# A change to a kernel

A Trainium2 kernel in raw Bass. Each change is traced through the code before it is run; then its result is given, and at the end why.

## The inputs

From the reference program:

~~~python
D_MODEL = 1024
BATCH = 1
SEQ = 1024
DEPTH = 1
CHUNK = 64
D_MIX = D_MODEL
D_A = D_MIX // 2
H_A = 4
C_A = D_A // H_A
MIX_BLOCK = 128
D_B = D_MIX - D_A
HEAD_DIM = 64
H_B = D_B // HEAD_DIM
KV_B = 2
GQA = H_B // KV_B
WINDOW = 128
WIN_CHUNKS = WINDOW // CHUNK
N_BUCKETS = 32
MAX_DISTANCE = 128
IN_WIDTH = 2 * D_A + D_B + 2 * KV_B * HEAD_DIM
D_FF = -(-8 * D_MODEL // (3 * 256)) * 256
EPS = 1e-6
NEG = -1e30
kernel_name = "hybrid_sgu_swa_sink_t5_trunk"
_drawn_inputs = setup_inputs
def setup_inputs(seed: int = 0) -> dict:
    key = jax.random.key(seed)
    ks = jax.random.split(key, 18)
    f32 = jnp.float32
    nrm = lambda k, shape, s: jax.random.normal(k, shape, f32) * s
    return {
        "x": nrm(ks[0], (BATCH, SEQ, D_MODEL), 1.0),
        "mix_norm_g": 1.0 + nrm(ks[1], (DEPTH, D_MODEL), 0.05),
        "w_in": nrm(ks[2], (DEPTH, D_MODEL, IN_WIDTH), D_MODEL ** -0.5),
        "sgu_ln_g": 1.0 + nrm(ks[3], (DEPTH, D_A), 0.05),
        "sgu_ln_b": nrm(ks[4], (DEPTH, D_A), 0.02),
        "sgu_w": nrm(ks[5], (DEPTH, H_A, MIX_BLOCK, MIX_BLOCK), MIX_BLOCK ** -0.5),
        "sgu_b": 1.0 + nrm(ks[6], (DEPTH, H_A, MIX_BLOCK), 0.1),
        "sinks": nrm(ks[7], (DEPTH, H_B), 0.5),
        "rel_bias": nrm(ks[8], (N_BUCKETS, H_B), 0.5),
        "group_norm_g": 1.0 + nrm(ks[9], (DEPTH, D_MIX), 0.05),
        "w_out": nrm(ks[10], (DEPTH, D_MIX, D_MODEL), D_MIX ** -0.5),
        "ffn_norm_g": 1.0 + nrm(ks[11], (DEPTH, D_MODEL), 0.05),
        "w_gate": nrm(ks[12], (DEPTH, D_MODEL, D_FF), D_MODEL ** -0.5),
        "w_up": nrm(ks[13], (DEPTH, D_MODEL, D_FF), D_MODEL ** -0.5),
        "w_down": nrm(ks[14], (DEPTH, D_FF, D_MODEL), D_FF ** -0.5),
        "final_norm_g": 1.0 + nrm(ks[15], (D_MODEL,), 0.05),
    }
def setup_inputs(seed=0):
    import zlib
    import numpy as np
    out = dict(_drawn_inputs(seed))
    spreads = {}
    factors = {'sgu_ln_g': 11.454, 'sgu_ln_b': 27.865, 'sinks': 46.696, 'sgu_b': 3.105}
    for name, (base, spread) in spreads.items():
        noise = np.random.default_rng([zlib.crc32(name.encode()), seed]).standard_normal(out[name].shape)
        drawn = base * np.exp(spread * noise) if base else spread * noise
        out[name] = __import__('jax').numpy.asarray(drawn.astype(out[name].dtype))
    for name, factor in factors.items():
        out[name] = (out[name] * factor).astype(out[name].dtype)
    return out
~~~

## The kernel

This version passes the check below. Parts that the changes do not touch are left out, as marked.

~~~python
import concourse.bass as bass
from concourse import mybir
from contextlib import ExitStack
def bucket_runs(chunk, window, n_buckets, max_distance):
    nb = n_buckets // 2
    exact = nb // 2
    assert max_distance == exact * 2 ** ((nb - exact) // 2)
    def bucket(rel):
        n = abs(rel)
        far = n if n < exact else min(exact + (n * n // (exact * exact)).bit_length() - 1, nb - 1)
        return (nb if rel > 0 else 0) + far
    runs = []
    for at, rel in enumerate(range(1 - window, chunk)):
        if runs and runs[-1][0] == bucket(rel):
            runs[-1][2] = at + 1
        else:
            runs.append([bucket(rel), at, at + 1])
    return runs
def hybrid_trunk_layer(nc, x, xT, mix_gT, w_in, sgu_ln_g, sgu_ln_b, sgu_w, sgu_b, sinks, rel_bias,
                       group_norm_g, w_out, ffn_norm_g, w_gate, w_up, w_down, final_norm_g, out):
    F32, F32R = mybir.dt.float32, mybir.dt.float32r
    ALU, ACT, AX = mybir.AluOpType, mybir.ActivationFunctionType, mybir.AxisListType
    P = 128
    ROWS, D = x.shape
    T = ROWS // P
    K = D // P
    DA = sgu_ln_g.shape[0]
    HA = sgu_w.shape[0]
    NBUCK, HB = rel_bias.shape
    DH = (D - DA) // HB
    KV = 2
    G = HB // KV
    CH = 64
    NCH = ROWS // CH
    WIN = 2 * CH
    KW = CH + P
    FT = w_gate.shape[1] // P
    IT = FT // 2
    HALF = ROWS // 2
    EPS, NEG = 1e-6, -1e30
    SCALE = DH ** -0.5
    C = 512
    HT = T // 2
    assert T == 8 and K == 8 and HA == 4 and G == 4 and D == 2 * C and DA == C
    BASE = -(-(nc.sbuf_usable_end - nc.sbuf_bytes_remaining) // 64) * 64
    def at(name, kb, shape, dtype=F32):
        n = 4
        for s in shape[1:]:
            n *= s
        offset = BASE + int(kb * 1024)
        assert offset + n <= nc.sbuf_usable_end, name
        return nc.alloc_sbuf_tensor_at(name, shape, dtype, offset=offset)
# ... lines 53 to 73 left out
    NV = K + 2 * HA
# ... lines 75 to 78 left out
    S = at("S", 8, [P, KV, 2, 2, WIN])
# ... lines 80 to 91 left out
    QT = HT
# ... lines 93 to 97 left out
    COMBO_RAW = {"T1": T14_raw[:, :, 0], "T4": T14_raw[:, :, 1], "T2": T23_raw[:, :, 0], "T3": T23_raw[:, :, 1], "B22": B22_raw[:]}
    COMBO_LO = {"T1": T14_lo[:, :, 0], "T4": T14_lo[:, :, 1], "T2": T23_lo[:, :, 0], "T3": T23_lo[:, :, 1], "B22": B22_lo[:]}
    COMBO_HI = {n: at(n + "_hi", a, [P, QT, 4, P], F32R)[:] for n, a in (("T2", 8), ("T1", 16), ("T3", 32), ("T4", 40), ("B22", 48))}
    COMBO_HI.update(B11=B11[:, :, 0], B21=B21[:, :, 0])
    COMBO_LO.update(B11=B11[:, :, 1], B21=B21[:, :, 1])
    LO_AT = {"P1": (168, 172), "P2": (176, 180), "P3": (184, 186), "P4": (88, 92), "P5": (72, 76), "P6": (64, 68), "P7": (80, 84)}
    HI_AT = {"P1": (170, 174), "P2": (178, 182), "P3": (202, 204), "P4": (90, 94), "P5": (74, 78), "P6": (66, 70), "P7": (82, 86)}
# ... lines 105 to 114 left out
    WQ = C // 2
    wd = at("wd", 162, [P, 4, WQ])
    SLOTS_AT = (128, 136, 144, 152, 64, 72, 80, 112, 120, 88, 96, 104)
    NSLOT = len(SLOTS_AT)
# ... lines 119 to 124 left out
    Y = at("Y", 32, [P, T, D])
# ... lines 126 to 128 left out
    def cols(n):
        c0[0] += n
        assert c0[0] <= 256
        return small[:, c0[0] - n:c0[0]]
# ... lines 133 to 137 left out
    ssqB, msB, rB = cols(T), cols(T), cols(T)
# ... lines 139 to 145 left out
    bias_dram = nc.dram_tensor("bias_by_offset", [CH, HB, KW], F32, kind="Internal")
    x2_dram = nc.dram_tensor("x2_rows", [T, P, D], F32, kind="Internal")
    a_dram = {n: nc.dram_tensor(f"act_{n}", [IT, P, C], F32, kind="Internal") for n in ("A11", "A12", "A22", "S1", "S2", "S3", "S4")}
    wT_dram = nc.dram_tensor("w_down_T", [IT, 4, P, C], F32, kind="Internal")
# ... lines 150 to 157 left out
    COL = {"k": 2 * DA + HB * DH, "v": 2 * DA + HB * DH + KV * DH}
    ITEMS = ["k", "v", "u0", "u1", "u2", "u3", "A0", "A1", "A2", "q0", "A3", "q1", "q2", "q3"]
    SLOT = {"k": 0, "v": 1, "u0": 2, "u1": 3, "u2": 0, "u3": 1, "q0": 2, "q1": 3, "q2": 0, "q3": 1}
    UNITS = [(c, h) for c in ("k", "v", "u0", "u1", "u2", "u3") for h in range(2)]
    UNITS += [(f"q{t}", h) for h in range(2) for t in range(G)]
    FREE = {"u2": 2, "u3": 4, "q0": 6, "q1": 8, "q2": 10, "q3": 12}
    NI, NU0, NQ0, NQ1 = len(ITEMS), 4, 12, 16
    NU = len(UNITS)
    PR = ("P1", "P2", "P6", "P5", "P7", "P3", "P4")
    OPENS = ("P1", "P2", "P5")
    ROWS_OF = {"P1": "B11", "P2": "B21", "P3": "B22", "P4": "T4", "P5": "T1", "P6": "T2", "P7": "T3"}
    IDX = {(p, m): 2 * n + m for n, p in enumerate(PR) for m in range(2)}
    NP = 2 * len(PR)
    PREP = [[("P1", 0), ("P1", 1), ("P2", 0), ("P6", 0), ("P2", 1), ("P6", 1)] + [(p, m) for p in ("P5", "P4", "P7", "P3") for m in range(2)]]
    PREP += [[(p, m) for p in ("P1", "P2", "P6", "P4", "P5", "P7", "P3") for m in range(2)]] * (IT - 1)
    SUMS = [[(n, m) for n in order for m in range(2)] for order in [("S1", "S2", "S4", "S3")] + [("S1", "S2", "S3", "S4")] * (IT - 1)]
    WD_AT = [[0]] + [[2 * i - 1, 2 * i] for i in range(1, IT - 1)] + [[2 * IT - 3, 2 * IT - 2, 2 * IT - 1]]
    OUT = [(0, 0), (0, 1)] + [u for r in range(T - 1) for u in ((r + 1, 0), (r + 1, 1), (r, 2), (r, 3))] + [(T - 1, 2), (T - 1, 3)]
    def out_at(r, n):
        return OUT.index((r, n)) + 1
    H2_BANK = {(r, kh): 7 for r in range(T) for kh in range(2)}
    H2_BANK.update({(T - 2, 1): 2, (T - 1, 0): 0, (T - 1, 1): 1})
    COMBOS = ("T1", "T3", "B22", "T4")
    BANK_A = ((3, 4), (2, 7))
    BANK_B, BANK_C = (5, 6), (0, 1)
    DOWN_BANK = {"P1": (2, 7, 5, 6), "P2": (3, 4, 0, 1)}
    DOWN_BANK.update(P6=DOWN_BANK["P1"], P7=DOWN_BANK["P1"], P4=DOWN_BANK["P1"], P5=DOWN_BANK["P2"], P3=DOWN_BANK["P2"])
    DOWN_A = {"P1": "A11", "P2": "A12", "P3": "S4", "P4": "A22", "P5": "S1", "P6": "S2", "P7": "S3"}
    DOWN_T = {"P5": 1, "P6": 3, "P7": 0, "P4": 2}
    DOWN_W = {"P1": (0, 0), "P2": (1, 0), "P3": (1, 1)}
    DOWN_Y = {"P1": (0, 0), "P2": (0, 0), "P6": (0, 1), "P5": (HT, 1), "P7": (HT, 1), "P3": (0, 1), "P4": (HT, 0)}
    STEPS = [(p, j) for p in PR for j in range(IT)]
    NSTEP = len(STEPS)
    AHEAD = 5
    def bank(i, p, m):
        return BANK_A[i % 2][m] if p in ("P1", "P6", "P7", "P4") else BANK_B[m] if p == "P2" else BANK_C[m]
    def summed_at(i, n, m):
        return 8 * i + SUMS[i].index((n, m)) + 1
    def split_at(i, p, m):
        return NP * i + PREP[i].index((p, m)) + 1
    def done_at(i, p, m):
        return NP * i + IDX[p, m] + 1
    WARM = 15
    ROOT_BANK, MIX_BANK = (2, 7), (3, 6)
    STORES = [[slice(0, D)]] * (T - 1) + [[slice(0, C), slice(C, D)]]
    with ExitStack() as ctx:
        ps = ctx.enter_context(nc.psum_tensor("ps", [P, 8, C], F32))
        def sem(name):
            return ctx.enter_context(nc.semaphore(name))
# ... lines 207 to 216 left out
        LOADED = [16 if k == 0 else 32 for k in range(K)]
# ... lines 218 to 229 left out
        p_T, pT_ready, pv_done, ybraw_ready, yb_hi_ready, yb_ready, yb_squared, yb_summed, yb_halved, yb_T, yb_totalled, msB_ready, rB_ready = (
            sem(n) for n in ("p_T", "pT_ready", "pv_done", "ybraw_ready", "yb_hi_ready", "yb_ready", "yb_squared", "yb_summed", "yb_halved", "yb_T", "yb_totalled",
                             "msB_ready", "rB_ready"))
# ... lines 233 to 253 left out
        def _(sp):
            def x_load(r):
                if r >= 4:
                    sp.wait_ge(x_sq, r - 3)
                sp.dma_start(xs[r % 4][:], xt[r]).then_inc(x_in[r % 4], 16)
            def xT_load(h, k):
                if h:
                    sp.wait_ge(hT_hi_ready, k + 1)
                sp.dma_start(hT_raw[h][:, k, :], xT[h, k]).then_inc(block_in[k], 16)
# ... lines 263 to 278 left out
            for k in range(K):
                sp.dma_start(wv_raw[k // 2][:, k % 2, :], w_in_k[:, k, DA:2 * DA]).then_inc(block_in[k] if k else wv0_in, 16)
                xT_load(0, k)
            sp.dma_start(rel_rep[:].rearrange("p b h -> p (b h)"),
                         rel_bias.rearrange("b h -> (b h)").partition_broadcast(CH)).then_inc(rel_in, 16)
            sp.dma_start(vecs[0:HA, :], group_norm_g[0:DA].rearrange("(k p) -> k p", p=P)).then_inc(setup_in, 16)
            sp.dma_start(vecs[HA:K, :].rearrange("t (g d) -> t g d", g=KV),
                         group_norm_g[DA:D].rearrange("(g t d) -> t g d", g=KV, t=G)).then_inc(setup_in, 16)
            sp.dma_start(vecs[K:K + HA, :], sgu_ln_g.rearrange("(k p) -> k p", p=P)).then_inc(setup_in, 16)
            sp.dma_start(vecs[K + HA:NV, :], sgu_ln_b.rearrange("(k p) -> k p", p=P)).then_inc(setup_in, 16)
# ... lines 289 to 388 left out
            def wd_load(n):
                i, q = n // 2, n % 2
                if n:
                    sp.wait_ge(wd_out, 16 * n)
                for f in range(2):
                    src = w_down_f[2 * i + f].rearrange("p (h n) -> p h n", h=2)[:, :, q * WQ:(q + 1) * WQ]
                    sp.dma_start(wd[:, 2 * f:2 * f + 2, :], src).then_inc(wd_in, 16)
            def wd_store(n):
                i, q = n // 2, n % 2
                sp.wait_ge(wd_summed, 4 * n + 4)
                dst = wT_dram.ap()[i].rearrange("t p n -> p t n")[:, :, q * WQ:(q + 1) * WQ]
                sp.dma_start(dst, wd[:]).then_inc(wd_out, 16)
            def step_load(s):
                p, j = STEPS[s]
                n = s % NSLOT
                if s >= NSLOT:
                    sp.wait_ge(step_done, s - NSLOT + 1)
                sp.dma_start(ra[n][:], a_dram[DOWN_A[p]].ap()[j]).then_inc(step_in[n], 16)
                if p in DOWN_W:
                    f, h = DOWN_W[p]
                    src = w_down_f[2 * j + f][:, h * C:(h + 1) * C]
                else:
                    src = wT_dram.ap()[j, DOWN_T[p]]
                sp.dma_start(rb[n][:], src).then_inc(step_in[n], 16)
# ... lines 413 to 481 left out
        def _(pool):
# ... lines 483 to 485 left out
            nc.gpsimd.affine_select(out=ident[:], in_=ident[:], compare_op=ALU.not_equal, fill=1.0, base=0,
                                    pattern=[[-1, P]], channel_multiplier=1).then_inc(ident_ready, 1)
            def root(src, ms, dst, n, mse, done, value):
                nc.gpsimd.tensor_scalar(ms, src, 1.0 / n, EPS, ALU.mult, ALU.add).then_inc(mse, 1)
                pool.wait_ge(mse, value)
                nc.gpsimd.tensor_tensor(dst, ms, minus_half[:, 0:dst.shape[1]], ALU.pow).then_inc(done, 1)
            def x_roots(h):
                cs = slice(HT * h, HT * h + HT)
                pool.wait_ge(x_sq, HT * h + HT)
                root(ssq_x[:, cs], ms_x[:, cs], rstd_x[:, cs], D, x_mse, x_rstd, h + 1)
            def v_root(r):
                pool.wait_ge(v_stats, r + 1)
                nc.gpsimd.tensor_scalar(ms_v[:, r:r + 1], mv_v[:, 2 * r + 1:2 * r + 2], EPS, None, ALU.add).then_inc(v_mse, 1)
                pool.wait_ge(v_mse, r + 1)
                nc.gpsimd.tensor_tensor(rstd_v[:, r:r + 1], ms_v[:, r:r + 1], minus_half[:, 0:1], ALU.pow).then_inc(v_rstd, 1)
# ... lines 501 to 519 left out
            def w_sum(i, n, m):
                sub = nc.gpsimd.tensor_tensor
                if n == "S1":
                    pool.wait_ge(A2_in[m], 32 * (i + 1))
                    if i:
                        pool.wait_ge(prod_done, done_at(i - 1, "P5", m))
                    sub(w_r["P5", m][:], A21s[m][:], A22s[m][:], ALU.add).then_inc(w_summed, 1)
                elif n == "S2":
                    if i:
# ... lines 529 to 538 left out
                else:
                    pool.wait_ge(A12_in[m], 16 * (i + 2))
                    if i:
                        pool.wait_ge(prod_done, done_at(i - 1, "P3", m))
                    pool.wait_ge(w_summed, summed_at(i, "S2", m))
                    sub(w_r["P3", m][:], w_r["P2", m][:], w_r["P6", m][:], ALU.subtract).then_inc(w_summed, 1)
            def yb_sums(r):
                pool.wait_ge(yb_squared, r + 1)
                nc.gpsimd.tensor_tensor(yb_sq[:, 0:2], yb_sq[:, 0:2], yb_sq[:, 2:4], ALU.add).then_inc(yb_halved, 1)
                pool.wait_ge(yb_halved, r + 1)
                if r:
                    pool.wait_ge(yb_T, r)
                nc.gpsimd.tensor_tensor(yb_sum4[:], yb_sq[:, 0], yb_sq[:, 1], ALU.add).then_inc(yb_summed, 1)
            yb_sums(0)
            for r in range(T):
                pool.wait_ge(yb_totalled, r + 1)
                root(ssqB[:, r:r + 1], msB[:, r:r + 1], rB[:, r:r + 1], DA, msB_ready, rB_ready, r + 1)
                if r == T - 1:
                    pool.wait_ge(out_done, out_at(T - 1, 1))
                    for n, m in SUMS[0][:2]:
                        w_sum(0, n, m)
                if r >= 1:
                    pool.wait_ge(x2_sq, r)
                    root(ssq2[:, r - 1:r], ms2[:, r - 1:r], rstd2[:, r - 1:r], D, ms2_ready, rstd2_ready, r)
                if r + 1 < T:
                    yb_sums(r + 1)
            for n, m in SUMS[0][2:5]:
                w_sum(0, n, m)
            def wd_sums(q):
                n = 4 * q
                pool.wait_ge(wd_in, 32 * (q + 1))
                for d, x, y in ((1, 1, 0), (3, 3, 1), (2, 2, 3), (0, 3, 0)):
                    nc.gpsimd.tensor_tensor(wd[:, d, :], wd[:, x, :], wd[:, y, :], ALU.subtract).then_inc(wd_summed, 1)
                    n += 1
                    pool.wait_ge(wd_summed, n)
            def a_sums(i):
                pool.wait_ge(a_ready, 4 * i + 3)
                if i:
                    pool.wait_ge(A12_S_out, 80 * i)
                nc.gpsimd.tensor_tensor(Q1[:], U2[:], U5[:], ALU.add).then_inc(a_summed, 1)
                if i:
                    pool.wait_ge(A12_S_out, 80 * i)
# ... lines 581 to 588 left out
            pool.wait_ge(x2_sq, T)
            root(ssq2[:, T - 1:T], ms2[:, T - 1:T], rstd2[:, T - 1:T], D, ms2_ready, rstd2_ready, T)
            w_sum(0, *SUMS[0][5])
            pool.wait_ge(x2n_ready, T)
# ... lines 593 to 609 left out
            pool.wait_ge(half_sq, HT)
            nc.gpsimd.tensor_scalar(ms_h, ssq_h, 1.0 / D, EPS, ALU.mult, ALU.add).then_inc(half_mse, 1)
            pool.wait_ge(half_mse, 1)
            for r in range(HT, T):
                pool.wait_ge(ssq_ready, r + 1)
                nc.gpsimd.tensor_scalar(ms_f[:, r:r + 1], ssq_f[:, r:r + 1], 1.0 / D, ms_h[:, r - HT:r - HT + 1], ALU.mult, ALU.add).then_inc(fin_mse, 1)
                pool.wait_ge(fin_mse, r + 1)
                nc.gpsimd.tensor_tensor(rstd_f[:, r:r + 1], ms_f[:, r:r + 1], minus_half[:, 0:1], ALU.pow).then_inc(fin_rstd, 1)
        @block.tensor
        def _(pe):
            mm = nc.tensor.matmul
            def split_mm(dst, lhs, rhs, start, stop, onto=False):
                mm(dst, lhs[0], rhs[0], start=start, stop=False, skip_group_check=onto)
                mm(dst, lhs[0], rhs[1], start=False, stop=False, skip_group_check=onto)
                return mm(dst, lhs[1], rhs[0], start=False, stop=stop, skip_group_check=onto)
            def gate_block(h, k):
                pe.wait_ge(hT_ready, K * h + k + 1)
                if h == 0:
                    pe.wait_ge(wv_split, k + 1)
                for t in range(HT):
                    rows = slice(t * P, (t + 1) * P)
                    last = split_mm(ps[:, HT * h + t, :], (hT_hi[h][:, k, rows], hT_lo[h][:, k, rows]), (wv_hi[:, k], wv_lo[:, k]), k == 0, k == K - 1)
                    if k == K - 1:
                        last.then_inc(va_done, 1)
            def roots_T(h):
                pe.wait_ge(x_rstd, h + 1)
                pe.wait_ge(v_ready, HT * h + 3 + h)
                for t in range(HT):
                    r = HT * h + t
                    last = nc.tensor.transpose(ps[:, ROOT_BANK[h], t * P:(t + 1) * P], rstd_x[:, r:r + 1].to_broadcast([P, P]), ident[:])
                last.then_inc(rstd_T, 1)
# ... lines 641 to 671 left out
            def unit(j):
                c, half = UNITS[j]
                pe.wait_ge(item_split, ITEMS.index(c) + 1)
                if NU0 + 2 <= j < NQ0 + 2:
                    pe.wait_ge(ya_mul, j - 1 - NU0)
                elif j >= 2:
                    pe.wait_ge(unit_out, j - 1)
                s = SLOT[c]
                for k in range(K):
                    last = split_mm(ps[:, j % 2, :], (w_hi[s][:, k], w_lo[s][:, k]), (hT_hi[half][:, k], hT_lo[half][:, k]), k == 0, k == K - 1)
                last.then_inc(unit_done, 1)
            def spatial(m):
                h, half = m // 2, m % 2
                pe.wait_ge(vn_ready, T)
                if m >= 2:
                    pe.wait_ge(ya_mixed, m - 1)
                else:
                    pe.wait_ge(Bc_ready, 1)
                for t in range(HT):
                    last = mm(ps[:, MIX_BANK[m % 2], t * P:(t + 1) * P], vn[:, HT * half + t, h * P:(h + 1) * P], sgu_wT[:, h, :], start=True, stop=True)
                last.then_inc(mix_done, 1)
            def ya_totals():
                pe.wait_ge(ya_summed, 2 * HA - 2)
                for half in range(2):
                    for t in range(HT):
                        last = nc.tensor.transpose(ps[:, ROOT_BANK[half], t * P:(t + 1) * P], ya_raw[half][:, t * P:(t + 1) * P], ident[:])
                last.then_inc(ya_total, 1)
            def value_windows(w):
                if w in (0, 3):
                    pe.wait_ge(ya_mixed, 2 * HA)
                else:
                    pe.wait_ge(ya_summed, 2 * HA - 2)
                for c in range(4):
                    a = (4 * w + c) * CH
                    last = nc.tensor.transpose(ps[:, 3 + w, c * P:(c + 1) * P], vT[:, a:a + WIN], ident[:])
                last.then_inc(vwin_T, 1)
# ... lines 708 to 740 left out
            def probs_T(r, ci):
                pe.wait_ge(pn_ready, r + 1)
                if ci == 1:
                    pe.wait_ge(pT_ready, 2 * r + 1)
                for g in range(KV):
                    for tp in range(2):
                        last = nc.tensor.transpose(ps[:, 5, (2 * g + tp) * P:(2 * g + tp + 1) * P], S[:, g, ci, tp, :], ident[:])
                last.then_inc(p_T, 1)
            def values(r):
                pe.wait_ge(pT_ready, 2 * r + 2)
                if r:
                    pe.wait_ge(yb_totalled, r)
                for ci in range(2):
                    for g in range(KV):
                        last = mm(ps[g * DH:(g + 1) * DH, 6, ci * G * CH:(ci + 1) * G * CH], V2[:, 2 * r + ci, g, :], pT[:, ci, g * G * CH:(g + 1) * G * CH],
                                  start=True, stop=True)
                last.then_inc(pv_done, 1)
            def yb_rows(r):
                pe.wait_ge(yb_summed, r + 1)
                nc.tensor.transpose(ps[:, 6, 0:P], yb_sum4[:], ident[:]).then_inc(yb_T, 1)
            unit(NQ1)
            logits(0)
# ... lines 763 to 834 left out
            def product(i, p, m):
# ... lines 836 to 850 left out
                elif p == "P2":
# ... lines 852 to 855 left out
                    else:
                        pe.wait_ge(yb_totalled, T)
                elif p == "P6":
                    pe.wait_ge(copied, 6 * i + 1 + m)
# ... lines 860 to 883 left out
            def down_tile(s, n, start, stop):
                p, j = STEPS[s]
                rows = slice(n * P, (n + 1) * P)
                slot = s % NSLOT
                return split_mm(ps[:, DOWN_BANK[p][n], :], (ra_hi[slot][:, rows], ra_lo[slot][:, rows]), (rb_hi[slot][:], rb_lo[slot][:]), start, stop, p not in OPENS)
# ... lines 889 to 912 left out
        def _(act_e):
            actv = nc.scalar.activation
            def square(r):
                act_e.wait_ge(x_in[r % 4], 16 * (r // 4 + 1))
                actv(xs[r % 4][:], xs[r % 4][:], ACT.Square, accum_out=ssq_x[:, r:r + 1]).then_inc(x_sq, 1)
            def xT_block(h, k):
                act_e.wait_ge(block_in[k], LOADED[k] + 16 * h)
                actv(hT_hi[h][:, k, :], hT_raw[h][:, k, :], ACT.Copy).then_inc(hT_hi_ready, 1)
            def wv_block(k):
                if k == 0:
                    act_e.wait_ge(wv0_in, 32)
                else:
                    act_e.wait_ge(block_in[k], LOADED[k])
                actv(wv_hi[:, k, :], wv_raw[k // 2][:, k % 2, :], ACT.Copy, scale=mix_g[:, k:k + 1]).then_inc(wv_hi_ready, 1)
            def gated_rows(r):
                act_e.wait_ge(va_done, r + 1)
                act_e.wait_ge(x_rstd, r // HT + 1)
                if r >= 4:
                    act_e.wait_ge(vn_ready, r - 3)
                actv(v_sb[r % 4][:], ps[:, r, :], ACT.Gelu_apprx_tanh, scale=rstd_x[:, r:r + 1]).then_inc(v_ready, 1)
            ARRIVED = [0, 0]
            def item(c):
# ... lines 935 to 937 left out
                if c[0] == "A":
                    m = int(c[1])
                    if m == 0:
                        act_e.wait_ge(va_done, T)
                        act_e.wait_ge(gains_ready, 1)
                    actv(woA_hi[:, m, :], raw[n % 2][:], ACT.Copy, scale=grp_g[:, m:m + 1]).then_inc(item_hi, 1)
                else:
                    if c in FREE:
# ... lines 946 to 971 left out
            def roots_copy(h):
                act_e.wait_ge(rstd_T, h + 1)
                if h:
                    act_e.wait_ge(setup_T, 1)
                actv(roots[h][:], ps[:, ROOT_BANK[h], :], ACT.Copy).then_inc(roots_ready, 1)
            roots_copy(0)
            for r in range(HT, T):
                gated_rows(r)
            roots_copy(1)
            def u_gelu(m):
                act_e.wait_ge(unit_out, NU0 + m + 1)
                u = ps[:, (NU0 + m) % 2, :]
                actv(u, u, ACT.Gelu_apprx_tanh).then_inc(u_ready, 1)
            def ya_hi_rows(m):
                h, half = m // 2, m % 2
                act_e.wait_ge(ya_mul, m + 1)
                if m == 0:
                    act_e.wait_ge(bias_out, 16)
                actv(ya[:, HT * half:HT * half + HT, 0, h, :], ya_raw[m % 2][:].rearrange("p (t n) -> p t n", n=P), ACT.Copy).then_inc(ya_hi_ready, 1)
            def ya_square(m):
                h, half = m // 2, m % 2
                act_e.wait_ge(ya_ready, m + 1)
                dst = ps[:, 4 + half, :] if h == 0 else ya_raw[half][:]
                actv(dst, ya_raw[half][:], ACT.Square).then_inc(ya_squared, 1)
            item("u2")
            item("u3")
            NEXT = {0: ["A0"], 1: ["A1"], 2: ["A2"], 3: ["q0"], 4: ["A3"], 5: ["q1"], 7: ["q2"]}
# ... lines 999 to 1007 left out
            def probabilities(r):
                act_e.wait_ge(negm_ready, r + 1)
                for g in range(KV):
                    for ci in range(2):
                        for tp in range(2):
                            n = 4 * g + 2 * ci + tp
                            last = actv(S[:, g, ci, tp, :], S[:, g, ci, tp, :], ACT.Exp, bias=neg_m[:, n:n + 1], accum_out=den[:, n:n + 1])
                    if g == 0:
                        yield
                last.then_inc(p_ready, 1)
                act_e.wait_ge(sinkd_ready, r + 1)
                actv(sink_e, sink_d, ACT.Exp).then_inc(sinke_ready, 1)
                yield
            def probs_to_sbuf(r, ci):
                act_e.wait_ge(p_T, 2 * r + ci + 1)
                if r:
                    act_e.wait_ge(pv_done, r)
                actv(pT[:, ci, :], ps[:, 5, :], ACT.Copy).then_inc(pT_ready, 1)
            def yb_to_sbuf(r):
                act_e.wait_ge(pv_done, r + 1)
                if r:
                    act_e.wait_ge(yb_ready, r)
                actv(yb_raw[:].rearrange("p t (c q) -> p t c q", c=2), ps[:, 6, :].rearrange("p (c t q) -> p t c q", c=2, t=G),
                     ACT.Copy).then_inc(ybraw_ready, 1)
                act_e.wait_ge(ybraw_ready, r + 1)
                if r >= 2:
                    act_e.wait_ge(out_done, out_at(r - 2, 3))
                actv(yb[r % 2][:, 0], yb_raw[:], ACT.Copy).then_inc(yb_hi_ready, 1)
            def yb_square(r):
                act_e.wait_ge(ybraw_ready, r + 1)
                if r:
                    act_e.wait_ge(yb_summed, r)
                else:
                    act_e.wait_ge(unit_out, NQ1)
                actv(yb_sq[:], yb_raw[:], ACT.Square).then_inc(yb_squared, 1)
            def yb_totals(r):
                act_e.wait_ge(yb_T, r + 1)
                actv(ps[:, 6, 0:P], ps[:, 6, 0:P], ACT.Copy, accum_out=ssqB[:, r:r + 1]).then_inc(yb_totalled, 1)
            def woB_piece(t):
                act_e.wait_ge(block_in[t], LOADED[t] + 48)
                if t == 0:
                    act_e.wait_ge(unit_done, NU)
                actv(woB_hi[:, t, :], woB_raw[t][:], ACT.Copy, scale=grp_g[:, HA + t:HA + t + 1]).then_inc(woB_hi_ready, 1)
            def x2_square(r):
                act_e.wait_ge(out_added, out_at(r, 3))
                if r and r < T - 1:
                    act_e.wait_ge(h2_T, 2 * r)
                actv((x2n if r < T - 1 else x2_sq_last)[:], xr[r % 3][:], ACT.Square, accum_out=ssq2[:, r:r + 1]).then_inc(x2_sq, 1)
            def h2_split(r, kh):
                flat = "p k n -> p (k n)"
                act_e.wait_ge(h2_T, 2 * r + kh + 1)
                src = ps[:, H2_BANK[r, kh], :]
                if r < HT:
                    actv((B11, B21)[kh][:, r, 0].rearrange(flat), src, ACT.Copy)
                    actv(T14_raw[:, r, kh].rearrange(flat), src, ACT.Copy).then_inc(combo_raw, 1)
                else:
                    dst = B22_raw[:, r - HT] if kh else T23_raw[:, r - HT, 1]
                    actv(dst.rearrange(flat), src, ACT.Copy).then_inc(combo_raw, 1)
            def T2_hi(t):
                act_e.wait_ge(T2_raw, t + 1)
                if t == 0:
                    act_e.wait_ge(pv_done, T)
                    act_e.wait_ge(p_T, 2 * T)
                actv(COMBO_HI["T2"][:, t].rearrange("p k n -> p (k n)"), T23_raw[:, t, 0].rearrange("p k n -> p (k n)"), ACT.Copy).then_inc(combo_hi, 1)
            def combo_to_hi(n):
                act_e.wait_ge(out_done, 4 * T)
                act_e.wait_ge(h2_ready, 2 * T - 2 if n == "T1" else 2 * T)
                actv(COMBO_HI[n].rearrange("p t k n -> p t (k n)"), COMBO_RAW[n].rearrange("p t k n -> p t (k n)"), ACT.Copy).then_inc(combo_hi, 1)
            def weight_hi(i, p, m):
                if p == "P1":
                    act_e.wait_ge(A11_in[m], 16 * (i + 1))
                elif p == "P2":
                    act_e.wait_ge(A12_in[m], 16 * (i + 2))
                elif p == "P4":
                    act_e.wait_ge(A2_in[m], 32 * (i + 1))
                    if i:
                        act_e.wait_ge(prod_done, done_at(i - 1, "P4", m))
                    else:
                        act_e.wait_ge(out_done, out_at(T - 1, 1))
                else:
                    act_e.wait_ge(w_summed, summed_at(i, {"P5": "S1", "P6": "S2", "P7": "S3", "P3": "S4"}[p], m))
                    if i == 0 and p == "P3":
                        act_e.wait_ge(x2n_ready, T)
                src = A22s[m] if p == "P4" else w_r[p, m]
                actv(w_h[p, m][:], src[:], ACT.Copy).then_inc(w_hi_ready, 1)
            for _half in probabilities(0):
                pass
            probs_to_sbuf(0, 0)
            probs_to_sbuf(0, 1)
            yb_to_sbuf(0)
            yb_square(0)
            for _half in probabilities(1):
                pass
            woB_piece(0)
            woB_piece(1)
            woB_piece(2)
            yb_totals(0)
            for r in range(T):
                if r + 1 < T:
                    probs_to_sbuf(r + 1, 0)
                if r == 0:
                    woB_piece(3)
                if r:
                    x2_square(r - 1)
                if r + 1 < T:
                    probs_to_sbuf(r + 1, 1)
                    if r:
                        yb_totals(r)
                    if r:
                        h2_split(r - 1, 0)
                exps = probabilities(r + 2) if r + 2 < T else None
                if exps:
                    next(exps)
                if r + 1 < T:
                    yb_to_sbuf(r + 1)
                if r + 1 < T:
                    yb_square(r + 1)
                if exps:
                    next(exps)
                if r and r + 1 < T:
                    h2_split(r - 1, 1)
                if r == T - 2:
                    yb_totals(r + 1)
                if r == T - 3:
                    weight_hi(0, "P1", 0)
                    weight_hi(0, "P1", 1)
                if r == T - 2:
                    T2_hi(0)
                    T2_hi(1)
            weight_hi(0, "P2", 0)
            weight_hi(0, "P6", 0)
            weight_hi(0, "P2", 1)
            x2_square(T - 1)
            weight_hi(0, "P6", 1)
            def copy_product(i, n):
                p, m = (("P1", 0), ("P1", 1), ("P6", 0), ("P6", 1), ("P5", 0), ("P5", 1))[n]
                act_e.wait_ge(prod_done, done_at(i, p, m))
                if i == 0 and n == 0:
# ... lines 1146 to 1169 left out
                else:
# ... lines 1171 to 1174 left out
                    else:
                        act_e.wait_ge(w_summed, summed_at(0, "S3", 0))
                actv(dst[:], ps[:, bank(i, p, m), :], ACT.Copy).then_inc(copied, 1)
            def gate_silu(i, n):
                if n < 3:
                    g = (G1, G5, G2)[n]
                    act_e.wait_ge(c_summed, 6 * i + 2 * n + 1)
                    actv(g[:], g[:], ACT.Silu).then_inc(silu_done, 1)
                else:
                    act_e.wait_ge(prod_done, done_at(i, "P4", 0))
                    act_e.wait_ge(a_ready, 4 * i + 2)
                    actv(G5[:], ps[:, bank(i, "P4", 0), :], ACT.Silu).then_inc(silu_done, 1)
            def step_to_hi(s):
                n = s % NSLOT
                act_e.wait_ge(step_in[n], 32 * (s // NSLOT + 1))
                actv(ra_hi[n][:], ra[n][:], ACT.Copy).then_inc(step_hi, 1)
                actv(rb_hi[n][:], rb[n][:], ACT.Copy).then_inc(step_hi, 1)
            for i in range(IT):
                nxt = i + 1 if i + 1 < IT else None
# ... lines 1194 to 1249 left out
            def row_square(r):
                if r < HT:
                    act_e.wait_ge(y_added, HT * (len(PR) - 2) + r + 1)
                    act_e.wait_ge(half_sq, HT)
                    if r:
                        act_e.wait_ge(ssq_ready, r)
                    actv(junk[:], Y[:, r, :], ACT.Square, accum_out=ssq_f[:, r:r + 1]).then_inc(ssq_ready, 1)
                else:
                    act_e.wait_ge(y_added, HT * (len(PR) - 1) + r - HT + 1)
                    act_e.wait_ge(ssq_ready, r)
                    actv(junk[:, 0:C], Y[:, r, 0:C], ACT.Square, accum_out=ssq_f[:, r:r + 1]).then_inc(ssq_ready, 1)
            for s in range(4, NSTEP):
                step_to_hi(s)
            for r in range(HT, T):
# ... lines 1264 to 1267 left out
                else:
                    act_e.wait_ge(half_sq, r - HT)
                actv(junk[:, C:D], Y[:, r, C:D], ACT.Square, accum_out=ssq_h[:, r - HT:r - HT + 1]).then_inc(half_sq, 1)
            for r in range(T):
                row_square(r)
        @block.vector
        def _(dve):
            tt, ts, stt = nc.vector.tensor_tensor, nc.vector.tensor_scalar, nc.vector.scalar_tensor_tensor
            copy = nc.vector.tensor_copy
            def xT_lo(h, k):
                dve.wait_ge(hT_hi_ready, K * h + k + 1)
                tt(hT_lo[h][:, k, :], hT_raw[h][:, k, :], hT_hi[h][:, k, :].bitcast(F32), ALU.subtract).then_inc(hT_ready, 1)
            def wv_block(k):
                dve.wait_ge(wv_hi_ready, k + 1)
                stt(wv_lo[:, k, :], wv_raw[k // 2][:, k % 2, :], mix_g[:, k:k + 1], wv_hi[:, k, :].bitcast(F32), ALU.mult, ALU.subtract).then_inc(wv_split, 1)
            def v_normal(r):
                dve.wait_ge(v_ready, r + 1)
                if r:
                    dve.wait_ge(v_stats, r)
                nc.vector.bn_stats(st_v, v_sb[r % 4][:]).then_inc(v_bn, 1)
                dve.wait_ge(v_bn, r + 1)
                nc.vector.bn_aggr(mv_v[:, 2 * r:2 * r + 2], st_v).then_inc(v_stats, 1)
            def v_centre(r):
                dve.wait_ge(v_rstd, r + 1)
                ts(vn[:, r, :], v_sb[r % 4][:], mv_v[:, 2 * r:2 * r + 1], rstd_v[:, r:r + 1], ALU.subtract, ALU.mult).then_inc(vn_ready, 1)
            def item(c):
                n = ITEMS.index(c)
                dve.wait_ge(item_hi, n + 1)
                if c[0] == "A":
                    m = int(c[1])
                    stt(woA_lo[:, m, :], raw[n % 2][:], grp_g[:, m:m + 1], woA_hi[:, m, :].bitcast(F32), ALU.mult, ALU.subtract).then_inc(item_split, 1)
                else:
                    s = SLOT[c]
                    for k in range(K):
                        last = stt(w_lo[s][:, k, :], raw[n % 2][:, k * P:(k + 1) * P], mix_g[:, k:k + 1], w_hi[s][:, k, :].bitcast(F32), ALU.mult, ALU.subtract)
                    last.then_inc(item_split, 1)
            def setup_copies():
                dve.wait_ge(setup_T, 2)
                copy(gains, ps[:, 4, 0:NV]).then_inc(gains_ready, 1)
                copy(sgu_wT[:].rearrange("p h n -> p (h n)"), ps[:, 5, :]).then_inc(wT_copied, 1)
                dve.wait_ge(wT_copied, 1)
                nc.vector.memset(sgu_wT[CH:P, :, 0:CH], 0.0).then_inc(wT_ready, 1)
            def offsets():
                dve.wait_ge(rowsum_done, 1)
# ... lines 1312 to 1362 left out
            def ya_mix(m):
# ... lines 1364 to 1373 left out
                stt(ya_raw[m % 2][:].rearrange("p (t n) -> p t n", n=P), ps[:, MIX_BANK[m % 2], :].rearrange("p (t n) -> p t n", n=P), ln_g[:, h:h + 1],
                    Bc[:, h, :].unsqueeze(1).to_broadcast([P, HT, P]), ALU.mult, ALU.add).then_inc(ya_mixed, 1)
            def ya_gate(m):
                dve.wait_ge(ya_mixed, m + 1)
                dve.wait_ge(u_ready, m + 1)
                tt(ya_raw[m % 2][:], ya_raw[m % 2][:], ps[:, (NU0 + m) % 2, :], ALU.mult).then_inc(ya_mul, 1)
            def ya_lo_rows(m):
                h, half = m // 2, m % 2
                rows = slice(HT * half, HT * half + HT)
                dve.wait_ge(ya_hi_ready, m + 1)
                tt(ya[:, rows, 1, h, :], ya_raw[m % 2][:].rearrange("p (t n) -> p t n", n=P), ya[:, rows, 0, h, :].bitcast(F32), ALU.subtract).then_inc(ya_ready, 1)
            def ya_sum(m):
                h, half = m // 2, m % 2
                dve.wait_ge(ya_squared, m + 1)
                total = ps[:, 4 + half, :]
                tt(ya_raw[half][:] if h == HA - 1 else total, total, ya_raw[half][:], ALU.add).then_inc(ya_summed, 1)
            def value_copy(w):
                dve.wait_ge(vwin_T, w + 1)
                copy(V2[:, 4 * w:4 * w + 4].rearrange("p c a d -> p (c a d)"), ps[:, 3 + w, :]).then_inc(vwin_ready, 1)
            NEXT = {0: ["A0"], 1: ["A1"], 2: ["A2"], 3: ["q0"], 4: ["A3"], 5: ["q1"], 7: ["q2"]}
# ... lines 1394 to 1423 left out
            def add_bias(r):
# ... lines 1425 to 1430 left out
                for g in range(KV):
                    last = tt(S[:, g].rearrange("p c a j -> p c (a j)"), ps[:, 3 + g, :].rearrange("p (c n) -> p c n", c=2),
                              bias[:, g].rearrange("p a j -> p (a j)").unsqueeze(1).to_broadcast([P, 2, 2 * WIN]), ALU.add)
                    last.then_inc(s_added, 1)
                dve.wait_ge(s_added, 2 * r + 3 if r else 2)
                if r == 0:
                    for g in range(KV):
                        last = nc.vector.memset(S[:, g, 0, :, 0:CH], NEG)
                    last.then_inc(s_added, 1)
                    dve.wait_ge(s_added, 3)
            def maxima(r):
                nc.vector.tensor_reduce(smax, S[:].rearrange("p g c a j -> p (g c a) j"), AX.X, ALU.max).then_inc(s_max, 1)
                dve.wait_ge(s_max, r + 1)
                stt(neg_m, smax, -1.0, neg_sink, ALU.mult, ALU.min).then_inc(negm_ready, 1)
                dve.wait_ge(negm_ready, r + 1)
                tt(sink_d, neg_m, neg_sink, ALU.subtract).then_inc(sinkd_ready, 1)
            def normal_probs(r):
                dve.wait_ge(p_ready, r + 1)
                dve.wait_ge(sinke_ready, r + 1)
                tt(den_all, den, sink_e, ALU.add).then_inc(den_ready, 1)
                dve.wait_ge(den_ready, r + 1)
                nc.vector.reciprocal(rden, den_all).then_inc(rden_ready, 1)
                dve.wait_ge(rden_ready, r + 1)
                flat = S[:].rearrange("p g c a j -> p (g c a) j")
                tt(flat, flat, rden.unsqueeze(2).to_broadcast([P, HB, WIN]), ALU.mult).then_inc(pn_ready, 1)
            def yb_lo(r):
                dve.wait_ge(yb_hi_ready, r + 1)
                tt(yb[r % 2][:, 1], yb_raw[:], yb[r % 2][:, 0].bitcast(F32), ALU.subtract).then_inc(yb_ready, 1)
            def woB_piece(t):
                dve.wait_ge(woB_hi_ready, t + 1)
                stt(woB_lo[:, t, :], woB_raw[t][:], grp_g[:, HA + t:HA + t + 1], woB_hi[:, t, :].bitcast(F32), ALU.mult, ALU.subtract).then_inc(woB_split, 1)
            def add_out(r, n):
                u, h = out_at(r, n) - 1, n % 2
                cs = slice(h * C, (h + 1) * C)
                dve.wait_ge(out_done, u + 1)
                if n == 0:
                    dve.wait_ge(x_in[r % 3], 32 + 16 * (r // 3 + 1))
                    if r == 0:
                        dve.wait_ge(rA_ready, 1)
                if n == 2:
                    dve.wait_ge(rB_ready, r + 1)
                    dve.wait_ge(out_added, out_at(r, 1))
                scale = (rA if n < 2 else rB)[:, r:r + 1]
                stt(xr[r % 3][:, cs], ps[:, u % 3, :], scale, xr[r % 3][:, cs], ALU.mult, ALU.add).then_inc(out_added, 1)
            def norm_x2(r):
                if r == 0:
                    dve.wait_ge(ffng_in, 16)
                else:
                    dve.wait_ge(h2_T, 2 * r)
                dve.wait_ge(rstd2_ready, r + 1)
                if r == T - 1:
                    stt(x2n[:, 0:C], xr[r % 3][:, 0:C], rstd2[:, r:r + 1], ffn_gB[:, 0:C], ALU.mult, ALU.mult).then_inc(x2n_half, 1)
                    stt(x2n[:, C:D], xr[r % 3][:, C:D], rstd2[:, r:r + 1], ffn_gB[:, C:D], ALU.mult, ALU.mult).then_inc(x2n_ready, 1)
                    return
                stt(x2n[:], xr[r % 3][:], rstd2[:, r:r + 1], ffn_gB[:], ALU.mult, ALU.mult).then_inc(x2n_ready, 1)
            def h2_lo(r, kh):
                flat = "p k n -> p (k n)"
                if r < HT:
                    dve.wait_ge(combo_raw, 2 * r + kh + 1)
                    hi, lo = ((B11, B21)[kh][:, r, hl].rearrange(flat) for hl in range(2))
                    tt(lo, ps[:, 7, :], hi.bitcast(F32), ALU.subtract).then_inc(h2_ready, 1)
                    return
                t = r - HT
                T1, T4, T2 = (x.rearrange(flat) for x in (T14_raw[:, t, 0], T14_raw[:, t, 1], T23_raw[:, t, 0]))
                dve.wait_ge(combo_raw, 2 * r + kh + 1)
                if kh == 0:
                    tt(T1, ps[:, H2_BANK[r, kh], :], T1, ALU.subtract).then_inc(h2_ready, 1)
                else:
                    dve.wait_ge(h2_ready, 2 * r + (r < T - 1))
                    tt(T2, ps[:, H2_BANK[r, kh], :], T1, ALU.subtract).then_inc(T2_raw, 1)
                    if r < T - 2:
                        h2_T3(r)
                    dve.wait_ge(T2_raw, t + 1)
                    tt(T4, T4, T2, ALU.subtract).then_inc(T4_raw, 1)
            def h2_T3(r):
                T3 = T23_raw[:, r - HT, 1].rearrange("p k n -> p (k n)")
                dve.wait_ge(combo_raw, 2 * r + 2)
                tt(T3, ps[:, H2_BANK[r, 1], :], T3, ALU.subtract).then_inc(h2_ready, 1)
            def T2_to_lo(t):
                flat = "p k n -> p (k n)"
                dve.wait_ge(combo_hi, t + 1)
                dve.wait_ge(T4_raw, t + 1)
                tt(T23_lo[:, t, 0].rearrange(flat), T23_raw[:, t, 0].rearrange(flat), COMBO_HI["T2"][:, t].rearrange(flat).bitcast(F32),
                   ALU.subtract).then_inc(combo_ready, 1)
            def combo_to_lo(n):
                c = "p t k n -> p t (k n)"
                dve.wait_ge(combo_hi, HT + COMBOS.index(n) + 1)
                tt(COMBO_LO[n].rearrange(c), COMBO_RAW[n].rearrange(c), COMBO_HI[n].rearrange(c).bitcast(F32), ALU.subtract).then_inc(combo_ready, 1)
            def weight_lo(i, p, m):
                dve.wait_ge(w_hi_ready, split_at(i, p, m))
                if p == "P1" and i:
                    dve.wait_ge(w_summed, summed_at(i, "S3", m))
                elif p == "P2":
                    dve.wait_ge(w_summed, summed_at(i, "S4", m))
                elif p == "P5":
                    dve.wait_ge(w_summed, summed_at(i, "S2", m))
                elif p == "P6":
                    dve.wait_ge(w_summed, summed_at(i, "S4", m))
                src = A22s[m] if p == "P4" else w_r[p, m]
                tt(w_l[p, m][:], src[:], w_h[p, m][:].bitcast(F32), ALU.subtract).then_inc(w_split, 1)
# ... lines 1531 to 1544 left out
            woB_piece(1)
            for r in range(T):
                if r:
                    norm_x2(r - 1)
                if r and r + 1 < T:
                    add_out(r + 1, 0)
                if r + 2 < T:
                    add_bias(r + 2)
                    maxima(r + 2)
                if r == 0:
                    woB_piece(2)
                    woB_piece(3)
                if r + 1 < T:
                    if r:
                        h2_lo(r - 1, 0)
                    add_out(r + 1, 1)
                    yb_lo(r + 1)
                add_out(r, 2)
                if r + 2 < T:
                    normal_probs(r + 2)
                if r and r + 1 < T:
                    h2_lo(r - 1, 1)
                add_out(r, 3)
                if r == T - 2:
                    T2_to_lo(0)
                    T2_to_lo(1)
                if r == T - 3:
                    weight_lo(0, "P1", 0)
                    weight_lo(0, "P1", 1)
            weight_lo(0, "P2", 0)
            weight_lo(0, "P6", 0)
            norm_x2(T - 1)
            h2_lo(T - 2, 0)
            h2_lo(T - 2, 1)
            weight_lo(0, "P2", 1)
            def sum_product(i, n):
                g, m = n // 2, n % 2
                dst = ((G1, U1[i % 2]), (G5, U5), (G2, U2))[g][m]
                p = ("P2", "P7", "P3")[g]
                dve.wait_ge(prod_done, done_at(i, p, m))
                dve.wait_ge(copied, 6 * i + (1, 5, 3)[g] + m)
                tt(dst[:], ps[:, bank(i, p, m), :], dst[:], ALU.add).then_inc(c_summed, 1)
            def gate(i, n):
                dve.wait_ge(silu_done, 4 * i + n + 1)
# ... lines 1589 to 1600 left out
            def step_to_lo(s):
                n = s % NSLOT
                dve.wait_ge(step_hi, 2 * s + 1)
                tt(ra_lo[n][:], ra[n][:], ra_hi[n][:].bitcast(F32), ALU.subtract)
                dve.wait_ge(step_hi, 2 * s + 2)
                tt(rb_lo[n][:], rb[n][:], rb_hi[n][:].bitcast(F32), ALU.subtract).then_inc(step_split, 1)
# ... lines 1607 to 1667 left out
            def add_product(q, n):
# ... lines 1669 to 1679 left out
                if q:
                    dve.wait_ge(y_added, HT * q)
                tt(Y[:, r0 + n, cs], ps[:, DOWN_BANK[p][n], :], Y[:, r0 + n, cs], ALU.add).then_inc(y_added, 1)
            def final(r):
                dve.wait_ge(fin_rstd, r + 1)
                for cs in STORES[r]:
                    stt(Y[:, r, cs], Y[:, r, cs], rstd_f[:, r:r + 1], fin_g[:, cs], ALU.mult, ALU.mult).then_inc(fin_ready, 1)
# ... lines 1687 to 1701 left out
_INS = ["x", "xT", "mix_gT", "w_in", "sgu_ln_g", "sgu_ln_b", "sgu_w", "sgu_b", "sinks", "rel_bias",
        "group_norm_g", "w_out", "ffn_norm_g", "w_gate", "w_up", "w_down", "final_norm_g"]
def kernel(**inputs):
# ... lines 1705 to 1712 left out
    for name in _INS:
# ... lines 1714 to 1717 left out
        args.append(nc.dram_tensor(f"in_{name}", a.shape, _mybir.dt.from_np(a.dtype), kind="ExternalInput").ap())
    shape = arrays["in_x"].shape
    out = nc.dram_tensor("out_0", shape, _mybir.dt.float32, kind="ExternalOutput").ap()
# ... lines 1721 to 1724 left out
~~~

## The check

Each version is built for the chip and then run in the instruction-level simulator with its race detector on. The run must end, and the outputs must be finite and agree with the reference within bounds. A version can fail by a data race, a semaphore race, a deadlock, NaN or inf, wrong values, a read of memory that it has not written, or a refusal by the build. The simulator fills memory that was never written with NaN and refuses most reads of bytes that still belong to an earlier tile.

## Change 1, to the kernel above

~~~diff
--- before.py
+++ after.py
@@ -1040,9 +1040,6 @@
                 else:
                     act_e.wait_ge(unit_out, NQ1)
                 actv(yb_sq[:], yb_raw[:], ACT.Square).then_inc(yb_squared, 1)
-            def yb_totals(r):
-                act_e.wait_ge(yb_T, r + 1)
-                actv(ps[:, 6, 0:P], ps[:, 6, 0:P], ACT.Copy, accum_out=ssqB[:, r:r + 1]).then_inc(yb_totalled, 1)
             def woB_piece(t):
                 act_e.wait_ge(block_in[t], LOADED[t] + 48)
                 if t == 0:
@@ -1101,7 +1098,6 @@
             woB_piece(0)
             woB_piece(1)
             woB_piece(2)
-            yb_totals(0)
             for r in range(T):
                 if r + 1 < T:
                     probs_to_sbuf(r + 1, 0)
@@ -1112,22 +1108,18 @@
                 if r + 1 < T:
                     probs_to_sbuf(r + 1, 1)
                     if r:
-                        yb_totals(r)
-                    if r:
                         h2_split(r - 1, 0)
                 exps = probabilities(r + 2) if r + 2 < T else None
                 if exps:
                     next(exps)
                 if r + 1 < T:
                     yb_to_sbuf(r + 1)
-                if r + 1 < T:
-                    yb_square(r + 1)
                 if exps:
                     next(exps)
                 if r and r + 1 < T:
                     h2_split(r - 1, 1)
-                if r == T - 2:
-                    yb_totals(r + 1)
+                if r + 1 < T:
+                    yb_square(r + 1)
                 if r == T - 3:
                     weight_hi(0, "P1", 0)
                     weight_hi(0, "P1", 1)
@@ -1456,6 +1448,9 @@
             def yb_lo(r):
                 dve.wait_ge(yb_hi_ready, r + 1)
                 tt(yb[r % 2][:, 1], yb_raw[:], yb[r % 2][:, 0].bitcast(F32), ALU.subtract).then_inc(yb_ready, 1)
+            def yb_totals(r):
+                dve.wait_ge(yb_T, r + 1)
+                nc.vector.tensor_reduce(ssqB[:, r:r + 1], ps[:, 6, 0:P], AX.X, ALU.add).then_inc(yb_totalled, 1)
             def woB_piece(t):
                 dve.wait_ge(woB_hi_ready, t + 1)
                 stt(woB_lo[:, t, :], woB_raw[t][:], grp_g[:, HA + t:HA + t + 1], woB_hi[:, t, :].bitcast(F32), ALU.mult, ALU.subtract).then_inc(woB_split, 1)
@@ -1557,8 +1552,11 @@
                 if r + 1 < T:
                     if r:
                         h2_lo(r - 1, 0)
+                    yb_totals(r)
                     add_out(r + 1, 1)
                     yb_lo(r + 1)
+                else:
+                    yb_totals(r)
                 add_out(r, 2)
                 if r + 2 < T:
                     normal_probs(r + 2)
~~~

### Trace

1. The hunks in order:
   - ACT loses `yb_totals(r)`: an in-place Copy of bank 6 columns 0..127 with `accum_out=ssqB`, which waits on `yb_T` and increments `yb_totalled`.
   - ACT loses the call `yb_totals(0)` ahead of its loop.
   - In the ACT loop the calls `yb_totals(r)` and `yb_totals(r + 1)` go. `yb_square(r + 1)` moves behind the second `next(exps)` and `h2_split(r - 1, 1)`.
   - DVE gains `yb_totals(r)`: a `tensor_reduce` add over `ps[:, 6, 0:P]` into `ssqB[:, r:r+1]`, with the same wait and increment.
   - The DVE loop calls it after `h2_lo(r - 1, 0)` and before `add_out(r + 1, 1)`, or before `add_out(T - 1, 2)` on the last trip.

2. Is the new operand legal? The input is [128, 128] fp32 in one PSUM bank, the output is one SBUF fp32 column, and the reduction runs along the free axis. The Trainium skill's PSUM page lets VectorE read PSUM. One tensor input is used, within the one-PSUM-input limit. It is legal, and the sum has the same meaning as `accum_out` of a Copy.

3. Does bank 6 stay ordered? `yb_rows(r)` transposes into `ps[:, 6, 0:P]` and increments `yb_T`; the reduce waits for `yb_T >= r + 1`. The next writer in bank 6, `values(r + 1)`, waits for `yb_totalled >= r + 1`, now set by the reduce itself. The earlier reader `yb_to_sbuf(r)` precedes through `ybraw_ready`, `yb_square`, `yb_summed`. The columns are written before they are read, and no engine meets the reduce in that bank in these lines.

4. Counts of `yb_totalled`: DVE issues it for r = 0..7, once each, through the two branches (`r + 1 < T` for 0..6, the `else` for 7). The total is 8, which agrees with `pe.wait_ge(yb_totalled, T)`. There is one incrementing engine, as before.

5. Does the moved `yb_square` hold up ACT? For r = 1 it now follows `h2_split(0, 1)`, which needs `h2_T >= 2`. That rests on `x2n` row 0, written by `norm_x2(0)`, and on the PE order, part of which is left out (`h2_transposed`, lines 763 to 834). From the printed lines this link alone cannot be decided. It does show that DVE's `norm_x2` matters, so its own wait needs to be followed.

6. Who releases `norm_x2`? DVE starts trip r with `if r: norm_x2(r - 1)`, and inside is `dve.wait_ge(rstd2_ready, r + 1)`; called with r - 1 this asks for `rstd2_ready >= r`. Pool makes that increment in its own trip r:
   - `pool.wait_ge(yb_totalled, r + 1)`, then the root for `rB`;
   - `if r >= 1: pool.wait_ge(x2_sq, r)`, then `root(ssq2[:, r - 1:r], ..., ms2_ready, rstd2_ready, r)`.

   So `rstd2_ready` reaches r only after Pool has passed `yb_totalled >= r + 1`.

7. Run by hand, with r = 0 first. DVE skips `norm_x2`, does `add_bias(2)`, `maxima(2)`, the two `woB_piece` calls, then `yb_totals(0)`. `yb_square(0)` is issued on ACT ahead of its loop, and Pool ran `yb_sums(0)` first, so no printed line of this chain blocks it. `yb_totalled` becomes 1. Pool trip 0 passes, sets `rB_ready` to 1, and goes to `yb_sums(1)`.

   r = 1: DVE begins with `norm_x2(0)`, which needs `rstd2_ready >= 1`. Pool trip 1 first needs `yb_totalled >= 2`. The second increment is `yb_totals(1)`, later in DVE's trip 1, after `norm_x2(0)`, `add_out(2, 0)`, `add_bias(3)`, `maxima(3)` and `h2_lo(0, 0)`.

8. Can anything break this ring? The Trainium skill's ScalarE/VectorE/GpSimdE queues are strict FIFO, so DVE cannot run `yb_totals(1)` ahead of the blocked `norm_x2(0)`, nor can Pool skip its wait. The only printed root that increments `rstd2_ready` apart from the loop is the one for row T - 1, after the loop on Pool. The removed ACT copy had supplied `yb_totalled = 2` in ACT trip 1, independent of DVE's `norm_x2(0)`: there it sat after `x2_square(0)` and `probs_to_sbuf(2, 1)` and before `h2_split(0, 0)`. That supplier is gone. A middle trip, r = 4, would show the same ring: `rstd2_ready >= 4` behind `yb_totalled >= 5`.

9. Last trip, for completeness: `norm_x2(6)` asks for `rstd2_ready >= 7`, Pool trip 7 asks for `yb_totalled >= 8`, and the call sits later on DVE. It has the same form but would not be reached.

10. Weighing: the new reduce is legal and bank 6 is guarded. The PE order behind the moved `yb_square` stays open but is not needed. The ring between DVE's `norm_x2(0)` and Pool's trip 1 is certain on every schedule and is met at r = 1, before any result could be compared. The forecast is a hang.

Verdict before the run: it deadlocks (chance of passing: 3 in 100).

### Result

The version deadlocked.

~~~text
DeadlockException: Deadlock detected!
simulate(): machine quiescent with 53 timeline(s) still parked — deadlock:
  core 0 I-1207: parked on SemWait { wait: SyncWait { sync_type: semaphore, id: 187, ant_name: Some("yb_totalled"), wait_mode: sem_ge_imm, wait_value: Some(2), wait_reg: None }, receive_overhead_ns: 35 }
  core 0 I-2966: parked on SemWait { wait: SyncWait { sync_type: semaphore, id: 200, ant_name: Some("x2n_ready"), wait_mode: sem_ge_imm, wait_value: Some(1), wait_reg: None }, receive_overhead_ns: 29 }
[cut]
~~~

## Trying a fix

Steps 6 to 8 found it. `yb_totalled` 2 fits Pool trip 1; `x2n_ready` 1 is likely PE's wait for `norm_x2(0)`; the rest is cut. Pool must issue the `rstd2_ready` root first: moving DVE's reduce instead would depend on PE order in left-out lines.

~~~diff
--- before.py
+++ after.py
@@ -552,4 +552,7 @@
             yb_sums(0)
             for r in range(T):
+                if r >= 1:
+                    pool.wait_ge(x2_sq, r)
+                    root(ssq2[:, r - 1:r], ms2[:, r - 1:r], rstd2[:, r - 1:r], D, ms2_ready, rstd2_ready, r)
                 pool.wait_ge(yb_totalled, r + 1)
                 root(ssqB[:, r:r + 1], msB[:, r:r + 1], rB[:, r:r + 1], DA, msB_ready, rB_ready, r + 1)
@@ -558,7 +561,4 @@
                     for n, m in SUMS[0][:2]:
                         w_sum(0, n, m)
-                if r >= 1:
-                    pool.wait_ge(x2_sq, r)
-                    root(ssq2[:, r - 1:r], ms2[:, r - 1:r], rstd2[:, r - 1:r], D, ms2_ready, rstd2_ready, r)
                 if r + 1 < T:
                     yb_sums(r + 1)
~~~

`x2_square(r - 1)` needs only `rB_ready` r, from Pool trip r - 1, so `rstd2_ready` r arrives before the wait for `yb_totalled` r + 1. DVE then reaches `yb_totals(r)`, on every trip including the last. All counts keep their values. The remaining risk is the PE order in left-out lines: `yb_square(r + 1)` still follows `h2_split(r - 1, 1)`, and a hidden second ring there would show now. The printed waits make that unlikely. Chance of passing: 82 in 100.

The patched version passed the check.

The run confirms that issuing the `rstd2_ready` root first cures the fault; the patched version was not run on a chip. The reduce stays on Vector. Given up: the `rB` root can no longer run ahead of Pool's `x2_sq` wait. The forecast's "needs only `rB_ready` r" is false: `x2_square` waits for `out_added`, for rows 1 to 6 also for `h2_T`. The reading of `x2n_ready` as PE's, and the PE order behind the moved `yb_square`, were guesses at left-out lines.

## Why change 1 failed

The rule comes from the code's waits and the Trainium skill's strict FIFO queues for VectorE and GpSimdE: a wait at the head of a queue holds back every increment behind it. Before the change ACT made the second increment of `yb_totalled`, after `x2_square(0)` and without waiting for `norm_x2(0)`, so Pool's order did no harm. By that rule a chip would hang too (not run).

The trace in hindsight. The forecast was right, and steps 6 to 8 decided it. The recount agrees: eight `yb_totalled` increments, and at the last trip 7 against 8.

The doubt of step 5, the moved `yb_square` behind `h2_split(0, 1)`, rested on the left-out `h2_transposed`. The patched version keeps that move, so in the simulator it does not block. The bank 6 reduce of steps 2 and 3 is also kept there.

To carry over. When the maker of a semaphore moves to another engine's queue, find each wait for it and check whether the instructions now ahead of the maker need, directly or through other engines, something that a waiter issues only after that wait.
